# A change to a kernel

A Trainium2 kernel in Tile. Each change is traced through the code before it is run; then its result is given, and at the end why.

## The inputs

From the reference program:

~~~python
D_MODEL = 1024
BATCH = 1
SEQ = 256
DEPTH = 2
CHUNK = 64
N_MIXERS = 2
N_GLA_LAYERS = (DEPTH + 1) // 2
N_LRU_LAYERS = DEPTH // 2
EPS = 1e-6
GLA_HEADS = 4
GLA_DK = D_MODEL // 2 // GLA_HEADS
GLA_DV = D_MODEL // GLA_HEADS
GLA_QK = GLA_HEADS * GLA_DK
GLA_VD = GLA_HEADS * GLA_DV
GLA_GATE_RANK = 16
GLA_GATE_TAU = 16.0
GLA_IN = 2 * GLA_QK + 2 * GLA_VD + GLA_GATE_RANK
LRU_WIDTH = D_MODEL
LRU_BLOCKS = 4
LRU_BLOCK_W = LRU_WIDTH // LRU_BLOCKS
CONV_W = 4
LRU_C = 8.0
N_EXPERTS = 16
N_GROUPS = 4
EXPERTS_PER_GROUP = N_EXPERTS // N_GROUPS
TOP_K = 2
D_EXPERT = 512
kernel_name = "hybrid_gla_rglru_grouped_moe_adaln"
_drawn_inputs = setup_inputs
def setup_inputs(seed: int = 0) -> dict:
    key = jax.random.key(seed)
    ks = iter(jax.random.split(key, 40))
    f32 = jnp.float32
    def nrm(shape, scale):
        return jax.random.normal(next(ks), shape, f32) * scale
    def gain(shape):
        return 1.0 + nrm(shape, 0.05)
    D = D_MODEL
    p = {}
    p["x"] = nrm((BATCH, SEQ, D), 1.0)
    p["c"] = nrm((BATCH, D), 1.0)
    p["gla_w_in"] = nrm((N_GLA_LAYERS, D, GLA_IN), D ** -0.5)
    p["gla_w_gate_up"] = nrm((N_GLA_LAYERS, GLA_GATE_RANK, GLA_QK), GLA_GATE_RANK ** -0.5)
    p["gla_b_gate"] = nrm((N_GLA_LAYERS, GLA_QK), 0.1)
    p["gla_norm_g"] = gain((N_GLA_LAYERS, GLA_DV))
    p["gla_w_out"] = nrm((N_GLA_LAYERS, GLA_VD, D), GLA_VD ** -0.5)
    p["lru_w_in"] = nrm((N_LRU_LAYERS, D, 2 * LRU_WIDTH), D ** -0.5)
    p["lru_conv_w"] = nrm((N_LRU_LAYERS, CONV_W, LRU_WIDTH), CONV_W ** -0.5)
    p["lru_conv_b"] = nrm((N_LRU_LAYERS, LRU_WIDTH), 0.02)
    p["lru_w_r"] = nrm((N_LRU_LAYERS, LRU_BLOCKS, LRU_BLOCK_W, LRU_BLOCK_W), LRU_BLOCK_W ** -0.5)
    p["lru_b_r"] = nrm((N_LRU_LAYERS, LRU_BLOCKS, LRU_BLOCK_W), 0.02)
    p["lru_w_i"] = nrm((N_LRU_LAYERS, LRU_BLOCKS, LRU_BLOCK_W, LRU_BLOCK_W), LRU_BLOCK_W ** -0.5)
    p["lru_b_i"] = nrm((N_LRU_LAYERS, LRU_BLOCKS, LRU_BLOCK_W), 0.02)
    u = jax.random.uniform(next(ks), (N_LRU_LAYERS, LRU_WIDTH), f32, 0.9, 0.999)
    a_base = u ** (1.0 / LRU_C)
    p["lru_lambda"] = jnp.log(a_base) - jnp.log1p(-a_base)
    p["lru_w_out"] = nrm((N_LRU_LAYERS, LRU_WIDTH, D), LRU_WIDTH ** -0.5)
    p["router_w"] = nrm((D, N_EXPERTS), D ** -0.5)
    p["router_bias"] = nrm((N_EXPERTS,), 0.01)
    p["moe_w_gate"] = nrm((DEPTH, N_EXPERTS, D, D_EXPERT), D ** -0.5)
    p["moe_w_up"] = nrm((DEPTH, N_EXPERTS, D, D_EXPERT), D ** -0.5)
    p["moe_w_down"] = nrm((DEPTH, N_EXPERTS, D_EXPERT, D), D_EXPERT ** -0.5)
    p["norm_mix_g"] = gain((DEPTH, D))
    p["norm_ffn_g"] = gain((DEPTH, D))
    p["ada_w"] = nrm((DEPTH, D, 6 * D), 0.5 * D ** -0.5)
    p["ada_b"] = nrm((DEPTH, 6 * D), 0.02)
    p["final_norm_g"] = gain((D,))
    return p
def setup_inputs(seed=0):
    import zlib
    import numpy as np
    out = dict(_drawn_inputs(seed))
    spreads = {}
    factors = {'lru_conv_b': 2.69, 'lru_b_r': 64.0, 'lru_b_i': 8.0}
    for name, (base, spread) in spreads.items():
        noise = np.random.default_rng([zlib.crc32(name.encode()), seed]).standard_normal(out[name].shape)
        drawn = base * np.exp(spread * noise) if base else spread * noise
        out[name] = __import__('jax').numpy.asarray(drawn.astype(out[name].dtype))
    for name, factor in factors.items():
        out[name] = (out[name] * factor).astype(out[name].dtype)
    return out
~~~

## The kernel

This version passes the check below. Parts that the changes do not touch are left out, as marked.

~~~python
from contextlib import ExitStack
import concourse.bass as bass
import concourse.tile as tile
from concourse import mybir
from concourse.bass import ds
F32 = mybir.dt.float32
I32 = mybir.dt.int32
AF = mybir.ActivationFunctionType
OP = mybir.AluOpType
AX = mybir.AxisListType
PSUM = bass.MemoryType.PSUM
P = 128
D = 1024
S = 256
NM = S // P
DE = 512
NE = 16
NG = 4
EPS = 1e-6
BIG = 1e30
FAR = 4096.0
UNITS = [
# ... lines 23 to 25 left out
    [("r", 1, 3), ("r", 8, 1)],
    [("r", 2, 3), ("r", 9, 1)],
    [("r", 3, 2), ("r", 4, 2)],
    [("r", 5, 2), ("r", 6, 2)],
    [("r", 7, 2), ("r", 10, 1), ("r", 11, 1)],
# ... lines 31 to 47 stand in the diff
    def get(self, name):
        assert self.names[self.at] == name, (self.names[self.at], name)
        self.ahead(self.at + self.look)
        t = self.tiles[self.at]
        self.tiles[self.at] = None
        self.at += 1
        return t
def trunk(ctx, tc, I, out):
# ... lines 56 to 79 stand in the diff
    after = cst.tile([P, P], F32, name="after")
    strict = cst.tile([P, P], F32, name="strict")
    chunk = cst.tile([P, 2], F32, name="chunk")
    iot = cst.tile([P, P], F32, name="iot")
    pid = cst.tile([P, 1], F32, name="pid")
    G.iota(iot, pattern=[[1, P]], base=0, channel_multiplier=0, allow_small_or_imprecise_dtypes=True)
    G.iota(pid, pattern=[[0, 1]], base=0, channel_multiplier=1, allow_small_or_imprecise_dtypes=True)
    V.memset(ones, 1.0)
    V.tensor_scalar(ident, iot, pid, None, op0=OP.is_equal)
    V.tensor_scalar(strict, iot, pid, None, op0=OP.is_gt)
# ... lines 90 to 92 left out
    V.tensor_scalar(after, iot, pid, None, op0=OP.is_lt)
    V.memset(after[64:128, 0:64], 0.0)
    half = cst.tile([P, 16], F32, name="half")
    V.memset(half, -0.5)
    utab = cst.tile([P, 8], F32, name="utab")
    G.iota(utab, pattern=[[P, 8]], base=0, channel_multiplier=0, allow_small_or_imprecise_dtypes=True)
    putab = cst.tile([P, 8], F32, name="putab")
    V.tensor_scalar(putab, utab, pid, None, op0=OP.add)
# ... lines 101 to 114 stand in the diff
    G.dma_start(rw.rearrange("p (h j) e -> p h (j e)", j=4), I["router_w"].rearrange("(h p j) e -> p h (j e)", p=P, j=4))
    rows = cst.tile([1, NE], F32, name="rows")
    G.dma_start(rows, I["router_bias"].rearrange("(o e) -> o e", o=1))
    cvr = cst.tile([64, P], F32, name="cvr")
    G.dma_start(cvr[0:32], I["lru_conv_w"][0].rearrange("j (c p) -> (j c) p", p=P))
    G.dma_start(cvr[32:40], I["lru_conv_b"][0].rearrange("(c p) -> c p", p=P))
    G.dma_start(cvr[40:48], I["lru_b_r"][0].rearrange("b (c p) -> (b c) p", p=P))
    G.dma_start(cvr[48:56], I["lru_b_i"][0].rearrange("b (c p) -> (b c) p", p=P))
    G.dma_start(cvr[56:64], I["lru_lambda"][0].rearrange("(c p) -> c p", p=P))
# ... lines 124 to 128 left out
    rb = cst.tile([P, NE], F32, name="rb")
    ps = bank()
# ... lines 131 to 155 left out
    def moe_piece(l, name, kind, i, s):
        src = I[name][l]
# ... lines 158 to 172 left out
    def plan(l, text):
        for n in text.split():
            if n[0] == "a":
                stream.add("a", *ada_pieces(l, int(n[1]), int(n[2])))
            elif n[0] == "A":
                stream.add("a", *ada_pieces(1, int(n[1]), int(n[2])))
            elif n[0] == "i":
                w = (gw_in, lw_in)[l]
                stream.add("i", k_piece(w, 0, int(n[1]) * 512), k_piece(w, 1, int(n[1]) * 512))
            elif n == "r":
                stream.add("r", gate_piece(I["lru_w_r"][0]), gate_piece(I["lru_w_i"][0]))
            elif n == "o":
# ... lines 185 to 205 stand in the diff
                A.copy(d, ps)
# ... lines 207 to 278 stand in the diff
            T.matmul(ps, hT[:, k, m * P:(m + 1) * P], w[k // 4][:, k % 4, :], start=k == 0, stop=k == 7)
        return ps
    def get2():
        return [stream.get("i").rearrange("p (j n) -> p j n", j=4) for _ in range(2)]
    def gla(h, hT):
        ps = bank()
        for k in range(8):
            T.matmul(ps[0:16, 0:S], wa[:, k, :], hT[:, k, :], start=k == 0, stop=k == 7)
        alr = sm.tile([17, S], F32, name="alr", bufs=1)
        V.memset(alr, 1.0)
        V.tensor_copy(alr[0:16], ps[0:16, 0:S])
        wgu = s2("wgu")[0:17]
        G.dma_start(wgu[0:16], I["gla_w_gate_up"][0])
# ... lines 292 to 298 stand in the diff
        for m in range(NM):
            A.copy(v[:, m, 0:512], tok_proj(hT, m, w))
        for m in range(NM):
            ps = bank()
            T.matmul(ps, alr[:, m * P:(m + 1) * P], wgu, start=True, stop=True)
            A.activation(ed[:, m], ps, AF.Abs)
            A.activation(ed[:, m], ed[:, m], AF.Exp, scale=-1.0)
            A.activation(ed[:, m], ed[:, m], AF.Ln, bias=1.0)
            V.scalar_tensor_tensor(la[:, m], ps, 0.0, ed[:, m], op0=OP.min, op1=OP.subtract)
# ... lines 308 to 323 left out
        for m in range(NM):
            ps = tok_proj(hT, m, w)
            for c in range(2):
                V.scalar_tensor_tensor(kd[:, 2 * m + c], ps, chunk[:, c:c + 1], ed[:, m], op0=OP.mult, op1=OP.mult)
        fill(2)
        qT = mid("qT").rearrange("p (h t) -> p h t", h=4)
        w = get2()
        for hd in range(4):
            ps = bank()
# ... lines 333 to 340 stand in the diff
                ps = bank()
                for hh in range(2):
                    hd = 2 * h2 + hh
                    T.matmul(ps[:, hh * 256:(hh + 1) * 256], kd[:, c, hd * P:(hd + 1) * P],
                             v[:, c // 2, hd * 256:(hd + 1) * 256], start=True, stop=True)
                for hh in range(2):
                    hd = 2 * h2 + hh
                    if c == 0:
                        V.tensor_copy(St[c][:, hd], ps[:, hh * 256:(hh + 1) * 256])
                    else:
                        V.scalar_tensor_tensor(St[c][:, hd], St[c - 1][:, hd], gam[:, hd * 4 + c:hd * 4 + c + 1],
                                               ps[:, hh * 256:(hh + 1) * 256], op0=OP.mult, op1=OP.add)
        ngB = sm.tile([P, 256], F32, name="ngB", bufs=1)
# ... lines 354 to 360 stand in the diff
                ps = tok_proj(hT, m, w)
                d = sg[:, m, hf * 512:(hf + 1) * 512]
                A.activation(d, ps, AF.Silu)
                d3 = d.rearrange("p (h n) -> p h n", h=2)
                V.tensor_mul(d3, d3, ngB[:, None, :].to_broadcast([P, 2, 256]))
# ... lines 366 to 372 stand in the diff
            junk = s2("tmp")
            for hd in range(4):
                o = pso[hd // 2][:, (hd % 2) * 256:(hd % 2 + 1) * 256]
                for c in range(2):
                    T.matmul(o[64 * c:64 * c + 64], qT[:, hd, m * P + 64 * c:m * P + 64 * c + 64], St[2 * m + c][:, hd],
                             start=True, stop=True)
# ... lines 379 to 390 stand in the diff
                for j in range(4):
                    k = 4 * b + j
                    T.transpose(ps[:, j * P:(j + 1) * P], sg[:, m, k * P:(k + 1) * P], ident)
                (A.copy if b == 0 else V.tensor_copy)(
                    oT[:, 4 * b:4 * b + 4, m * P:(m + 1) * P], ps.rearrange("p (j t) -> p j t", j=4))
        return oT
    def lru_consts():
        cv = cst.tile([P, 64], F32, name="cv")
        ps = bank()
# ... lines 400 to 407 left out
        A.activation(e, e, AF.Exp, scale=-1.0)
        V.tensor_scalar(s, e, 2.0, None, op0=OP.add)
# ... lines 410 to 412 left out
        V.tensor_scalar(t, q, 2.0 / 17.0, 2.0 / 15.0, op0=OP.mult, op1=OP.add)
        for n in (13, 11, 9, 7, 5, 3, 1):
            V.tensor_mul(t, t, q)
            V.tensor_scalar(t, t, 2.0 / n, None, op0=OP.add)
        V.tensor_mul(t, t, s)
        V.tensor_scalar(q, lam, -1.0, 0.0, op0=OP.mult, op1=OP.max)
        V.tensor_add(t, t, q)
        sp = cst.tile([P, 2, 8], F32, name="sp")
        V.tensor_scalar(sp[:, 0], t, -8.0, None, op0=OP.mult)
# ... lines 422 to 431 stand in the diff
                T.matmul(ps[:, 0:S], w[k // 4][:, k % 4, ct * P:(ct + 1) * P], hT[:, k, :], start=k == 0, stop=k == 7)
            return ps[:, 0:S]
        for cc in range(2):
# ... lines 435 to 452 stand in the diff
                    c = 2 * b + jt
                    ps = bank()
                    for it in range(2):
                        T.matmul(ps[:, 0:S], wg[:, 2 * b + it, jt * P:(jt + 1) * P], xc[:, 2 * b + it, :],
                                 start=it == 0, stop=it == 1)
                    A.activation(dst[:, c], ps[:, 0:S], AF.Sigmoid, bias=cv[:, off + c:off + c + 1])
# ... lines 459 to 465 left out
        fill(2)
        for c in range(8):
            A.activation(r[:, c], r[:, c], AF.Exp, scale=sp[:, 0, c:c + 1])
        for c in range(0, 8, 4):
            A.activation(th[:, c:c + 4], th[:, c:c + 4], AF.Sqrt)
        for c in range(0, 8, 4):
            q = slice(c, c + 4)
            G.tensor_tensor(ig[:, q], ig[:, q], xc[:, q], op=OP.mult)
            V.scalar_tensor_tensor(th[:, q], r[:, q], 1.0, th[:, q], op0=OP.add, op1=OP.mult)
# ... lines 475 to 590 stand in the diff
                for j in range(4):
                    for m in range(NM):
                        hv = h[:, m, :].rearrange("t (b p j) -> t b j p", b=2, j=4)
                        T.matmul(ps[:, j * P:(j + 1) * P], hv[:, b, j, :], oh[:, m], start=m == 0, stop=m == 1)
# ... lines 595 to 600 stand in the diff
            V.tensor_add(wt[:, 0], wt[:, 0], wt[:, 1])
            return wt[:, 0]
        def groups(unit):
            w = min(n for _, _, n in unit)
            w = {1: 1, 2: 2, 4: 4}[w]
            res, at = [], 0
            for i, (_, _, n) in enumerate(unit):
                for q in range(0, n, w):
                    res.append((i, (at + q) * 32, w * 32))
# ... lines 610 to 620 left out
        def down_proj(unit, aT):
            ps = [bank(), bank()]
            for s in range(2):
                w = [stream.get("u").rearrange("p (j n) -> p j n", j=2) for _ in unit]
                for j in range(2):
                    k = 2 * s + j
                    for hf in range(2):
                        for i, p0, n in groups(unit):
                            T.matmul(ps[hf][p0:p0 + n], aT[:, k, p0:p0 + n], w[i][:, j, hf * 512:(hf + 1) * 512],
                                     start=k == 0, stop=k == 3)
            return ps
        def scatter(y, wt):
            for m in range(NM):
                for hf in range(2):
                    sl = slice(hf * 512, (hf + 1) * 512)
# ... lines 636 to 646 stand in the diff
            pu = up_proj(unit, xg)
            act = s2("act")
# ... lines 649 to 655 stand in the diff
            for k in range(4):
                T.transpose(ps[:, k * P:(k + 1) * P], av[:, k // 2, k % 2, :], ident)
            aT = s2("aT").rearrange("p (k t) -> p k t", k=4)
            A.copy(aT, ps.rearrange("p (k t) -> p k t", k=4))
            py = down_proj(unit, aT)
            for hf in range(2):
                sl = slice(hf * 512, (hf + 1) * 512)
                V.tensor_mul(y[:, sl], py[hf], g2[:, sl])
            pend = (y, wt)
            y = yn
        scatter(*pend)
        flag = nc.values_load(R["flag"][0:1, 0:1], min_val=0, max_val=1)
        with tc.If(flag > 0):
# ... lines 669 to 712 stand in the diff
    h, hT = norm_mod(g, s)
# ... lines 714 to 746 stand in the diff
        "router_bias", "moe_w_gate", "moe_w_up", "moe_w_down", "norm_mix_g", "norm_ffn_g", "ada_w", "ada_b",
        "final_norm_g"]
def kernel(**inputs):
    import numpy as np
# ... lines 751 to 763 left out
~~~

## The check

Each version is built for the chip and then run in the instruction-level simulator with its race detector on. The run must end, and the outputs must be finite and agree with the reference within bounds. A version can fail by a data race, a semaphore race, a deadlock, NaN or inf, wrong values, a read of memory that it has not written, or a refusal by the build. The simulator fills memory that was never written with NaN and refuses most reads of bytes that still belong to an earlier tile. Tile gives a tile its slot at its first write; tiles of one tag take their slots in the order in which the code first writes them, while other ready work may be reordered; a deadlock over slots is found when the kernel is built. The race detector takes semaphore waits and drains, with what follows from them, as order. Queue order serves between TensorE's matmuls and transposes, except in the row-tile case below; on another engine it does not order a compute instruction's write after an earlier compute instruction's read, whatever the distance. It also counts as data races, when nothing orders them, two engines on one PSUM bank and 32-partition quadrant, reads included; two matmuls from different row tiles of one tiling mode into one bank and quadrant; and two Pool instructions in which different Q7 cores both read or both write the same 16 partitions, the cores being counted from each operand's start partition. A wait on an engine's compute instruction covers its earlier compute instructions. Most reads of SBUF or PSUM bytes last written under another tensor's name are refused, padding included.

## Change 1, to the kernel above

~~~diff
--- before.py
+++ after.py
@@ -31,17 +31,20 @@
 ]
 NS = 4
 ND = NE - NS
-RING = 12
+SLOTS = 15
 class Stream:
     def __init__(self, pool, look):
         self.pool, self.look = pool, look
         self.fns, self.names, self.tiles = [], [], []
         self.at = 0
+        self.also = {}
     def add(self, name, *fns):
         self.fns.extend(fns)
         self.names.extend([name] * len(fns))
     def ahead(self, n):
         while len(self.tiles) < min(n, len(self.fns)):
+            if len(self.tiles) in self.also:
+                self.also.pop(len(self.tiles))()
             t = self.pool.tile([P, 2048], F32, name="w")
             self.fns[len(self.tiles)](t)
             self.tiles.append(t)
@@ -56,24 +59,22 @@
     nc = tc.nc
     V, A, G, T = nc.vector, nc.scalar, nc.gpsimd, nc.tensor
     cst = ctx.enter_context(tc.tile_pool(name="cst", bufs=1))
-    ring = ctx.enter_context(tc.tile_pool(name="ring", bufs=RING))
+    ring = ctx.enter_context(tc.tile_pool(name="ring", bufs=SLOTS))
     wk = ctx.enter_context(tc.tile_pool(name="wk", bufs=1))
     sm = ctx.enter_context(tc.tile_pool(name="sm", bufs=2))
     pp = ctx.enter_context(tc.tile_pool(name="pp", bufs=8, space=PSUM))
-    stream = Stream(ring, RING)
+    stream = Stream(ring, SLOTS - 4)
     def bank():
         return pp.tile([P, 512], F32, name="ps")
     def big(name):
-        return wk.tile([P, 2080], F32, name="big", tag="big", bufs=4)
+        return ring.tile([P, 2048], F32, name="w")
     def mid(name):
-        return wk.tile([P, 1024], F32, name="mid", tag="mid", bufs=4)
+        return wk.tile([P, 1024], F32, name="mid", tag="mid", bufs=3)
     def s2(name):
-        return sm.tile([P, 512], F32, name="s2", tag="s2", bufs=5)
+        return sm.tile([P, 512], F32, name="s2", tag="s2", bufs=6)
     x = cst.tile([P, NM, D], F32, name="x")
     cond = cst.tile([P, 8], F32, name="cond")
-    G.dma_start(cond, I["c"].rearrange("b (p j) -> p (b j)", j=8))
-    for m in range(NM):
-        A.dma_start(x[:, m, :], I["x"][0, m * P:(m + 1) * P, :])
+    nc.sync.dma_start(cond, I["c"].rearrange("b (p j) -> p (b j)", j=8))
     A.activation(cond, cond, AF.Silu)
     ident = cst.tile([P, P], F32, name="ident")
     ones = cst.tile([P, P], F32, name="ones")
@@ -101,14 +102,19 @@
     desc = cst.tile([P, 16], F32, name="desc")
     V.tensor_scalar(desc, iot[:, 0:16], -1.0, 16.0, op0=OP.mult, op1=OP.add)
     rtab = cst.tile([P, 3, ND], F32, name="rtab")
-    be = cst.tile([P, NE], F32, name="be")
-    ce = cst.tile([P, NE], F32, name="ce")
+    bc = cst.tile([P, 2, NE], F32, name="bc")
+    be, ce = bc[:, 0], bc[:, 1]
+    bc0 = cst.tile([P, 2, NE], F32, name="bc0")
+    V.memset(bc0, 0.0)
     for u, unit in enumerate(UNITS):
         at = 0
         for kind, i, n in unit:
             b, c = (be[:, i:i + 1], ce[:, i:i + 1]) if kind == "s" else (rtab[:, 0, i:i + 1], rtab[:, 1, i:i + 1])
             G.memset(b, float(u * P + at * 32))
             G.memset(c, float(n * 32))
+            if kind == "s":
+                G.memset(bc0[:, 0, i:i + 1], float(u * P + at * 32))
+                G.memset(bc0[:, 1, i:i + 1], float(n * 32))
             at += n
     G.iota(rtab[:, 2, :], pattern=[[1, ND]], base=NS, channel_multiplier=0, allow_small_or_imprecise_dtypes=True)
     rw = cst.tile([P, 8, NE], F32, name="rw")
@@ -185,21 +191,30 @@
                 stream.add("o", *[row_piece(I[("gla_w_out", "lru_w_out")[l]][0], q) for q in range(4)])
             else:
                 stream.add("u", *moe_pieces(l, UNITS[int(n[1])]))
-    plan(0, "a10 a11 a00 a01 i2 i3 a20 i1 a21 a40 i0 a41 i4 a30 a31 i5 a50 a51 o u0 u1 u2 u3 u4 u5 u6 A10 A11 A00 A01 u7")
-    plan(1, "i2 i3 a20 r a21 a40 i0 a41 a30 i1 a31 a50 o a51 u0 u1 u2 u3 u4 u5 u6 u7")
-    def bcast_row(src, dst):
-        r = mid("nrow")[0:1]
+    def load_x():
+        for m in range(NM):
+            nc.sync.dma_start(x[:, m, :], I["x"][0, m * P:(m + 1) * P, :])
+    stream.also[4] = load_x
+    plan(0, "a10 a11 a00 a01 i2 i3 a20 i1 a21 a40 i0 a41 a30 i4 a31 a50 i5 a51 A10 A11 A00 A01 o u0 u1 u2 u3 u4 u5 u6 u7")
+    plan(1, "i2 i3 a20 r a21 a40 i0 a41 a30 i1 a31 a50 a51 o u0 u1 u2 u3 u4 u5 u6 u7")
+    def bcast_row(src):
+        r = s2("row")[0:1]
         G.dma_start(r, src.rearrange("(o n) -> o n", o=1))
-        for hf in range(2):
-            ps = bank()
-            T.matmul(ps, ones[0:1, :], r[:, hf * 512:(hf + 1) * 512], start=True, stop=True)
-            A.copy(dst[:, hf * 512:(hf + 1) * 512], ps)
+        ps = bank()
+        T.matmul(ps, ones[0:1, :], r, start=True, stop=True)
+        d = s2("gain")
+        A.copy(d, ps)
+        return d
     jobs, owed = [], []
+    zb = cst.tile([P, 512], F32, name="zb")
+    V.memset(zb, 0.0)
     def ada(l, which, dst, gain=None):
         jobs.extend((l, which, hf, dst, gain) for hf in range(2))
     def settle():
         while owed:
             acc, d, gain = owed.pop(0)
+            if gain is not None:
+                gain = bcast_row(gain)
             ps = bank()
             T.matmul(ps, ones, acc, start=True, stop=True)
             if gain is None:
@@ -207,72 +222,88 @@
             else:
                 V.scalar_tensor_tensor(d, ps, 1.0, gain, op0=OP.add, op1=OP.mult)
     def fill(n=1):
-        settle()
         for _ in range(min(n, len(jobs))):
             l, which, hf, dst, gain = jobs.pop(0)
             sl = slice(hf * 512, (hf + 1) * 512)
             acc = s2("acc")
             col = which * D + hf * 512
-            ab = s2("ab")[0:1]
-            G.dma_start(ab, I["ada_b"][l:l + 1, col:col + 512])
+            G.dma_start(zb[0:1], I["ada_b"][l:l + 1, col:col + 512])
             for hh in range(2):
                 w = stream.get("a").rearrange("p (j n) -> p j n", j=4)
                 for j in range(4):
                     k = hh * 4 + j
-                    if k == 0:
-                        V.tensor_scalar(acc, w[:, j], cond[:, 0:1], None, op0=OP.mult)
-                    else:
-                        V.scalar_tensor_tensor(acc, w[:, j], cond[:, k:k + 1], acc, op0=OP.mult, op1=OP.add)
-            G.tensor_tensor(acc[0:1], acc[0:1], ab, op=OP.add)
-            owed.append((acc, dst[:, sl], gain[:, sl] if gain is not None else None))
+                    V.scalar_tensor_tensor(acc, w[:, j], cond[:, k:k + 1], acc if k else zb, op0=OP.mult, op1=OP.add)
+            settle()
+            owed.append((acc, dst[:, sl], gain[sl] if gain is not None else None))
     def drain():
         while jobs:
             fill()
         settle()
     def scale_shift(l, i):
-        gB = mid("gB")
-        bcast_row(I["norm_mix_g" if i == 0 else "norm_ffn_g"][l], gB)
-        g = wk.tile([P, D], F32, name="gsc")
-        s = wk.tile([P, D], F32, name="gsh")
-        ada(l, 3 * i + 1, g, gB)
+        g = wk.tile([P, D], F32, name="gsc", bufs=2)
+        s = wk.tile([P, D], F32, name="gsh", bufs=2)
+        ada(l, 3 * i + 1, g, I["norm_mix_g" if i == 0 else "norm_ffn_g"][l])
         ada(l, 3 * i, s)
         return g, s
     def gate_vec(l, i):
         g = wk.tile([P, D], F32, name="gate", bufs=2)
         ada(l, 3 * i + 2, g)
         return g
-    def rstd_of(src, ss, n, width):
-        V.tensor_scalar(ss, ss, 1.0 / width, EPS, op0=OP.mult, op1=OP.add)
-        G.tensor_tensor(ss, ss, half[:, 0:n], op=OP.pow)
+    def stats(m):
+        ss = sm.tile([P, 2], F32, name="ss")
+        junk = s2("junk")
+        for hf in range(2):
+            A.activation(junk, x[:, m, hf * 512:(hf + 1) * 512], AF.Square, scale=1.0 / 32.0,
+                         accum_out=ss[:, hf:hf + 1])
+        r = sm.tile([P, 1], F32, name="rstd")
+        V.scalar_tensor_tensor(r, ss[:, 0:1], EPS, ss[:, 1:2], op0=OP.add, op1=OP.add)
+        G.tensor_tensor(r, r, half[:, 0:1], op=OP.pow)
+        return r
+    def new_h():
+        return wk.tile([P, NM, D], F32, name="h"), wk.tile([P, 8, S], F32, name="hT")
+    def modulate(h, m, r, g, s):
+        for hf in range(2):
+            sl = slice(hf * 512, (hf + 1) * 512)
+            V.scalar_tensor_tensor(h[:, m, sl], x[:, m, sl], r, g[:, sl], op0=OP.mult, op1=OP.mult)
+            V.tensor_add(h[:, m, sl], h[:, m, sl], s[:, sl])
+    def turn_h(h, hT, m):
+        hv = h[:, m, :].rearrange("t (b p j) -> t b j p", b=2, j=4)
+        for b in range(2):
+            ps = bank()
+            for j in range(4):
+                T.transpose(ps[:, j * P:(j + 1) * P], hv[:, b, j, :], ident)
+            (A.copy if b == 0 else V.tensor_copy)(
+                hT[:, 4 * b:4 * b + 4, m * P:(m + 1) * P], ps.rearrange("p (j t) -> p j t", j=4))
     def norm_mod(g, s):
-        h = wk.tile([P, NM, D], F32, name="h")
-        hT = wk.tile([P, 8, S], F32, name="hT")
-        for m in range(NM):
-            ss = sm.tile([P, 1], F32, name="ss")
-            A.activation(h[:, m, :], x[:, m, :], AF.Square, accum_out=ss)
-            rstd_of(None, ss, 1, D)
-            V.scalar_tensor_tensor(h[:, m, :], x[:, m, :], ss, g, op0=OP.mult, op1=OP.mult)
-            V.tensor_add(h[:, m, :], h[:, m, :], s)
-            hv = h[:, m, :].rearrange("t (b p j) -> t b j p", b=2, j=4)
-            for b in range(2):
-                ps = bank()
-                for j in range(4):
-                    T.transpose(ps[:, j * P:(j + 1) * P], hv[:, b, j, :], ident)
-                (A.copy if b == 0 else V.tensor_copy)(
-                    hT[:, 4 * b:4 * b + 4, m * P:(m + 1) * P], ps.rearrange("p (j t) -> p j t", j=4))
+        h, hT = new_h()
+        for m in range(NM):
+            modulate(h, m, stats(m), g, s)
+            turn_h(h, hT, m)
         return h, hT
-    def out_proj(yT, gate):
+    def out_route(yT, gate, g, s):
         w = [stream.get("o").rearrange("p (j n) -> p j n", j=2) for _ in range(4)]
-        for m in range(NM):
-            for hf in range(2):
-                sl = slice(hf * 512, (hf + 1) * 512)
-                ps = bank()
-                for k in range(8):
-                    T.matmul(ps, yT[:, k, m * P:(m + 1) * P], w[k // 2][:, k % 2, sl], start=k == 0, stop=k == 7)
-                tmp = s2("tmp")
-                V.tensor_mul(tmp, ps, gate[:, sl])
-                V.tensor_add(x[:, m, sl], x[:, m, sl], tmp)
-            settle()
+        stream.look = SLOTS - 2
+        h, hT = new_h()
+        R = route_begin()
+        def part(m, hf):
+            sl = slice(hf * 512, (hf + 1) * 512)
+            ps = bank()
+            for k in range(8):
+                T.matmul(ps, yT[:, k, m * P:(m + 1) * P], w[k // 2][:, k % 2, sl], start=k == 0, stop=k == 7)
+            tmp = s2("tmp")
+            V.tensor_mul(tmp, ps, gate[:, sl])
+            V.tensor_add(x[:, m, sl], x[:, m, sl], tmp)
+        part(0, 0)
+        part(0, 1)
+        modulate(h, 0, stats(0), g, s)
+        part(1, 0)
+        turn_h(h, hT, 0)
+        route_tile(R, hT, 0)
+        part(1, 1)
+        modulate(h, 1, stats(1), g, s)
+        turn_h(h, hT, 1)
+        route_tile(R, hT, 1)
+        return h, hT, R
     def tok_proj(hT, m, w):
         ps = bank()
         for k in range(8):
@@ -292,7 +323,7 @@
         G.dma_start(wgu[16:17], I["gla_b_gate"])
         ng = s2("ngr")[0:1, 0:256]
         G.dma_start(ng, I["gla_norm_g"])
-        v = big("v").rearrange("p n -> p n")[:, 0:2048].rearrange("p (m n) -> p m n", m=2)
+        v = big("v").rearrange("p (m n) -> p m n", m=2)
         la = mid("la").rearrange("p (m n) -> p m n", m=2)
         ed = mid("ed").rearrange("p (m n) -> p m n", m=2)
         w = get2()
@@ -333,8 +364,8 @@
             for k in range(8):
                 T.matmul(ps[:, 0:S], w[k // 4][:, k % 4, hd * P:(hd + 1) * P], hT[:, k, :], start=k == 0, stop=k == 7)
             A.activation(qT[:, hd], ps[:, 0:S], AF.Copy, scale=128.0 ** -0.5)
-        fill()
-        Sb = [big("S")[:, 0:2048].rearrange("p (c n) -> p c n", c=2) for _ in range(2)]
+        fill(2)
+        Sb = [big("S").rearrange("p (c n) -> p c n", c=2) for _ in range(2)]
         St = [Sb[c // 2][:, c % 2].rearrange("p (h n) -> p h n", h=4) for c in range(4)]
         for c in range(4):
             for h2 in range(2):
@@ -354,7 +385,7 @@
         ps = bank()
         T.matmul(ps[:, 0:256], ones[0:1, :], ng, start=True, stop=True)
         A.copy(ngB, ps[:, 0:256])
-        sg = big("sg")[:, 0:2048].rearrange("p (m n) -> p m n", m=2)
+        sg = big("sg").rearrange("p (m n) -> p m n", m=2)
         def g_part(hf):
             w = get2()
             for m in range(NM):
@@ -366,7 +397,7 @@
         g_part(0)
         fill(2)
         g_part(1)
-        fill(2)
+        fill(1)
         for m in range(NM):
             pso = [bank(), bank()]
             ss = sm.tile([P, 4], F32, name="ss4")
@@ -379,12 +410,13 @@
             for hd in range(4):
                 o = pso[hd // 2][:, (hd % 2) * 256:(hd % 2 + 1) * 256]
                 A.activation(junk[:, 0:256], o, AF.Square, accum_out=ss[:, hd:hd + 1])
-            rstd_of(None, ss, 4, 256)
+            V.tensor_scalar(ss, ss, 1.0 / 256.0, EPS, op0=OP.mult, op1=OP.add)
+            G.tensor_tensor(ss, ss, half[:, 0:4], op=OP.pow)
             for hd in range(4):
                 o = pso[hd // 2][:, (hd % 2) * 256:(hd % 2 + 1) * 256]
                 d = sg[:, m, hd * 256:(hd + 1) * 256]
                 V.scalar_tensor_tensor(d, o, ss[:, hd:hd + 1], d, op0=OP.mult, op1=OP.mult)
-        oT = big("oT")[:, 0:2048].rearrange("p (k t) -> p k t", k=8)
+        oT = big("oT").rearrange("p (k t) -> p k t", k=8)
         for m in range(NM):
             for b in range(2):
                 ps = bank()
@@ -422,10 +454,8 @@
         V.tensor_scalar(sp[:, 1], t, 4.0, None, op0=OP.mult)
         return cv, sp
     def lru(h, hT, cv, sp):
-        xpb = big("xp")
-        xp = xpb.rearrange("p (c t) -> p c t", c=8)
-        xc = big("xc")[:, 0:2048].rearrange("p (c t) -> p c t", c=8)
-        V.memset(xp[:, :, 0:3], 0.0)
+        xp = big("xp").rearrange("p (c t) -> p c t", c=8)
+        xc = big("xc").rearrange("p (c t) -> p c t", c=8)
         def chan(w, ct):
             ps = bank()
             for k in range(8):
@@ -435,18 +465,17 @@
             w = get2()
             for ct in range(4):
                 c = 4 * cc + ct
-                A.copy(xp[:, c, 3:3 + S], chan(w, ct))
-                V.tensor_scalar(xc[:, c], xp[:, c, 0:S], cv[:, c:c + 1], cv[:, 32 + c:33 + c], op0=OP.mult, op1=OP.add)
+                A.copy(xp[:, c], chan(w, ct))
+                V.tensor_scalar(xc[:, c], xp[:, c], cv[:, 24 + c:25 + c], cv[:, 32 + c:33 + c], op0=OP.mult, op1=OP.add)
                 for j in range(1, 4):
-                    V.scalar_tensor_tensor(xc[:, c], xp[:, c, j:j + S], cv[:, 8 * j + c:8 * j + c + 1], xc[:, c],
-                                           op0=OP.mult, op1=OP.add)
+                    V.scalar_tensor_tensor(xc[:, c, j:], xp[:, c, 0:S - j], cv[:, 24 - 8 * j + c:25 - 8 * j + c],
+                                           xc[:, c, j:], op0=OP.mult, op1=OP.add)
         fill()
         wr = stream.get("r").rearrange("p (b n) -> p b n", b=8)
         wi = stream.get("r").rearrange("p (b n) -> p b n", b=8)
-        r = big("r")[:, 0:2048].rearrange("p (c t) -> p c t", c=8)
-        ig = xpb[:, 0:2048].rearrange("p (c t) -> p c t", c=8)
-        th = big("th")[:, 0:2048].rearrange("p (c t) -> p c t", c=8)
-        gb = h.rearrange("p m (j t) -> p (m j) t", j=4)
+        r = big("r").rearrange("p (c t) -> p c t", c=8)
+        ig = xp
+        th = big("th").rearrange("p (c t) -> p c t", c=8)
         def gates(wg, dst, off):
             for b in range(4):
                 for jt in range(2):
@@ -475,116 +504,116 @@
             V.tensor_mul(th[:, q], th[:, q], ig[:, q])
         for c in range(8):
             V.tensor_tensor_scan(xc[:, c], r[:, c], th[:, c], 0.0, OP.mult, OP.add)
+        gb = big("gb").rearrange("p (c t) -> p c t", c=8)
         for cc in range(2):
             w = get2()
             for ct in range(4):
                 c = 4 * cc + ct
                 A.activation(gb[:, c], chan(w, ct), AF.Gelu_apprx_tanh)
-            fill(2)
+            fill(2 + cc)
         for c in range(0, 8, 4):
             V.tensor_mul(gb[:, c:c + 4], xc[:, c:c + 4], gb[:, c:c + 4])
         return gb
-    def route(l, hT):
+    def rt(name, *shape):
+        return sm.tile([P, *shape], F32, name="r_" + name, bufs=1)
+    def route_begin():
+        A.activation(rt("pre", 1), half[:, 0:1], AF.Sigmoid)
+        return dict(sc=rt("sc", NM, NE), oh=rt("oh", NM, 2, NE), ohs=rt("ohs", NM, NE), wv=rt("wv", NM, 2), ps=bank())
+    def route_tile(R, hT, m):
         ps = bank()
-        for m in range(NM):
-            for k in range(8):
-                T.matmul(ps[:, m * NE:(m + 1) * NE], hT[:, k, m * P:(m + 1) * P], rw[:, k, :], start=k == 0, stop=k == 7)
-        def t(name, *shape):
-            return sm.tile([P, *shape], F32, name="r_" + name, bufs=1)
-        sc, sel = t("sc", NM, NE), t("sel", NM, NE)
-        A.activation(sc.rearrange("p m e -> p (m e)"), ps[:, 0:NM * NE], AF.Sigmoid)
-        V.tensor_add(sel, sc, rb[:, None, :].to_broadcast([P, NM, NE]))
-        s4 = sel.rearrange("p m (g k) -> p (m g) k", k=4)
-        pr, gs = t("pr", NM * NG, 6), t("gs", NM, NG)
+        for k in range(8):
+            T.matmul(ps[:, 0:NE], hT[:, k, m * P:(m + 1) * P], rw[:, k, :], start=k == 0, stop=k == 7)
+        sc, oh, ohs, wv = R["sc"][:, m], R["oh"][:, m], R["ohs"][:, m], R["wv"][:, m]
+        sel, pr, gs, goh = rt("sel", NE), rt("pr", NG, 6), rt("gs", NG), rt("goh", NG)
+        A.activation(sc, ps[:, 0:NE], AF.Sigmoid)
+        V.tensor_add(sel, sc, rb)
+        s4 = sel.rearrange("p (g k) -> p g k", k=4)
         V.tensor_add(pr[:, :, 0:3], s4[:, :, 0:3], s4[:, :, 1:4])
         V.tensor_add(pr[:, :, 3:5], s4[:, :, 0:2], s4[:, :, 2:4])
         V.tensor_add(pr[:, :, 5:6], s4[:, :, 0:1], s4[:, :, 3:4])
-        V.tensor_reduce(gs.rearrange("p m g -> p (m g)"), pr, axis=AX.X, op=OP.max)
-        def first_max(src, n, dst, name):
-            mx = t("mx" + name, NM)
+        V.tensor_reduce(gs, pr, axis=AX.X, op=OP.max)
+        def first_max(src, n, dst):
+            mx = rt("mx", 1)
             V.tensor_reduce(mx, src, axis=AX.X, op=OP.max)
-            V.tensor_tensor(dst, src, mx[:, :, None].to_broadcast([P, NM, n]), op=OP.is_equal)
-            V.tensor_mul(dst, dst, desc[:, None, 16 - n:16].to_broadcast([P, NM, n]))
+            V.scalar_tensor_tensor(dst, src, mx, desc[:, 16 - n:16], op0=OP.is_equal, op1=OP.mult)
             V.tensor_reduce(mx, dst, axis=AX.X, op=OP.max)
-            V.tensor_tensor(dst, dst, mx[:, :, None].to_broadcast([P, NM, n]), op=OP.is_equal)
-        goh = t("goh", NM, NG)
-        first_max(gs, NG, goh, "g")
+            V.tensor_scalar(dst, dst, mx, None, op0=OP.is_equal)
+        first_max(gs, NG, goh)
         V.tensor_scalar(goh, goh, BIG, -BIG, op0=OP.mult, op1=OP.add)
-        V.tensor_tensor(s4, s4, goh.rearrange("p m g -> p (m g)")[:, :, None].to_broadcast([P, NM * NG, 4]), op=OP.add)
-        oh = t("oh", 2, NM, NE)
-        first_max(sel, NE, oh[:, 0], "a")
+        V.tensor_tensor(s4, s4, goh[:, :, None].to_broadcast([P, NG, 4]), op=OP.add)
+        first_max(sel, NE, oh[:, 0])
         V.scalar_tensor_tensor(sel, oh[:, 0], -4.0 * BIG, sel, op0=OP.mult, op1=OP.add)
-        first_max(sel, NE, oh[:, 1], "b")
-        ohs = t("ohs", NM, NE)
+        first_max(sel, NE, oh[:, 1])
         V.tensor_add(ohs, oh[:, 0], oh[:, 1])
-        ps = bank()
-        T.matmul(ps[:, 0:NE], strict, ohs[:, 0], start=True, stop=True)
-        T.matmul(ps[:, NE:2 * NE], ones, ohs[:, 0], start=True, stop=False)
-        T.matmul(ps[:, NE:2 * NE], strict, ohs[:, 1], start=False, stop=True)
-        T.matmul(ps[:, 2 * NE:3 * NE], ones, ohs[:, 0], start=True, stop=False)
-        T.matmul(ps[:, 2 * NE:3 * NE], ones, ohs[:, 1], start=False, stop=True)
-        pw, wv, den = t("pw", 2, NM, NE), t("wv", 2, NM), t("den", NM)
-        for c in range(2):
-            V.tensor_mul(pw[:, c], oh[:, c], sc)
-        V.tensor_reduce(wv.rearrange("p c m -> p (c m)"), pw.rearrange("p c m e -> p (c m) e"), axis=AX.X, op=OP.add)
-        V.tensor_add(den, wv[:, 0], wv[:, 1])
-        V.reciprocal(den, den)
-        V.tensor_mul(wv, wv, den[:, None, :].to_broadcast([P, 2, NM]))
-        cnt = t("cnt", 3, NE)
-        V.tensor_copy(cnt.rearrange("p a e -> p (a e)"), ps[:, 0:3 * NE])
-        key, cmp, rank = t("key", ND), t("cmp", ND, ND), t("rank", ND)
-        V.scalar_tensor_tensor(key, cnt[:, 2, NS:], 16.0, desc[:, NS:], op0=OP.mult, op1=OP.add)
+        ps = R["ps"]
+        if m == 0:
+            T.matmul(ps[:, 0:NE], strict, R["ohs"][:, 0], start=True, stop=True)
+        else:
+            T.matmul(ps[:, NE:2 * NE], ones, R["ohs"][:, 0], start=True, stop=False)
+            T.matmul(ps[:, NE:2 * NE], strict, R["ohs"][:, 1], start=False, stop=True)
+            T.matmul(ps[:, 2 * NE:3 * NE], ones, R["ohs"][:, 0], start=True, stop=False)
+            T.matmul(ps[:, 2 * NE:3 * NE], ones, R["ohs"][:, 1], start=False, stop=True)
+    def slots(R, tab, name):
+        pos = R["ps"][:, 0:2 * NE].rearrange("p (m e) -> p m e", m=NM)
+        ov, sl = rt("ov" + name, NM, NE), rt("sl", NM, NE)
+        pw, sv, su = rt("pw", NM, 2, NE), rt("sv" + name, NM * 2), rt("su" + name, NM * 2, 8)
+        V.tensor_tensor(ov, pos, tab[:, 1, None, :].to_broadcast([P, NM, NE]), op=OP.is_ge)
+        V.tensor_tensor(sl, pos, tab[:, 0, None, :].to_broadcast([P, NM, NE]), op=OP.add)
+        V.scalar_tensor_tensor(sl, ov, FAR, sl, op0=OP.mult, op1=OP.add)
+        V.tensor_tensor(pw, R["oh"], sl[:, :, None, :].to_broadcast([P, NM, 2, NE]), op=OP.mult)
+        V.tensor_reduce(sv, pw.rearrange("p m c e -> p (m c) e"), axis=AX.X, op=OP.add)
+        V.tensor_tensor(su, sv[:, :, None].to_broadcast([P, 4, 8]), utab[:, None, :].to_broadcast([P, 4, 8]),
+                        op=OP.subtract)
+        return ov, sv, su
+    def route_end(l, R):
+        cnt = rt("cnt", NE)
+        V.tensor_copy(cnt, R["ps"][:, 2 * NE:3 * NE])
+        key, cmp, rank = rt("key", ND), rt("cmp", ND, ND), rt("rank", ND)
+        V.scalar_tensor_tensor(key, cnt[:, NS:], 16.0, desc[:, NS:], op0=OP.mult, op1=OP.add)
         V.tensor_tensor(cmp, key[:, None, :].to_broadcast([P, ND, ND]), key[:, :, None].to_broadcast([P, ND, ND]),
                         op=OP.is_gt)
         V.tensor_reduce(rank, cmp, axis=AX.X, op=OP.add)
         V.tensor_tensor(cmp, rank[:, :, None].to_broadcast([P, ND, ND]),
                         iot[:, None, 0:ND].to_broadcast([P, ND, ND]), op=OP.is_equal)
-        prod = t("prod", ND, ND)
-        for i, dst in ((0, be), (1, ce)):
-            V.tensor_mul(prod, cmp, rtab[:, i, None, :].to_broadcast([P, ND, ND]))
-            V.tensor_reduce(dst[:, NS:], prod, axis=AX.X, op=OP.add)
+        prod, ordf = rt("prod", ND, ND), rt("ordf", ND)
         V.tensor_mul(prod, cmp.rearrange("p e r -> p r e"), rtab[:, 2, None, :].to_broadcast([P, ND, ND]))
-        ordf = t("ordf", ND)
         V.tensor_reduce(ordf, prod, axis=AX.X, op=OP.add)
         ordi = sm.tile([1, ND], I32, name="r_ordi")
         V.tensor_copy(ordi, ordf[0:1])
         order[l] = ordi
-        sl, ov = t("sl", NM, NE), t("ov", NM, NE)
-        V.tensor_add(sl, cnt[:, 0:2], be[:, None, :].to_broadcast([P, NM, NE]))
-        V.tensor_tensor(ov, cnt[:, 0:2], ce[:, None, :].to_broadcast([P, NM, NE]), op=OP.is_ge)
-        V.scalar_tensor_tensor(sl, ov, FAR, sl, op0=OP.mult, op1=OP.add)
-        sv = t("sv", 2, NM)
-        for c in range(2):
-            V.tensor_mul(pw[:, c], oh[:, c], sl)
-        V.tensor_reduce(sv.rearrange("p c m -> p (c m)"), pw.rearrange("p c m e -> p (c m) e"), axis=AX.X, op=OP.add)
-        su = t("su", 4, 8)
-        V.tensor_tensor(su, sv.rearrange("p c m -> p (c m)")[:, :, None].to_broadcast([P, 4, 8]),
-                        utab[:, None, :].to_broadcast([P, 4, 8]), op=OP.subtract)
-        fl = t("fl", 2)
-        ovf = t("ovf", NE)
-        V.tensor_tensor(ovf, cnt[:, 2], ce, op=OP.is_gt)
-        V.tensor_reduce(fl[:, 0:1], ovf, axis=AX.X, op=OP.max)
+        for i, dst in ((0, be), (1, ce)):
+            V.tensor_mul(prod, cmp, rtab[:, i, None, :].to_broadcast([P, ND, ND]))
+            V.tensor_reduce(dst[:, NS:], prod, axis=AX.X, op=OP.add)
+        ov, sv, su = slots(R, bc, "")
+        pw, den, wv = rt("pw", NM, 2, NE), rt("den", NM), R["wv"]
+        V.tensor_tensor(pw, R["oh"], R["sc"][:, :, None, :].to_broadcast([P, NM, 2, NE]), op=OP.mult)
+        V.tensor_reduce(wv.rearrange("p m c -> p (m c)"), pw.rearrange("p m c e -> p (m c) e"), axis=AX.X, op=OP.add)
+        V.tensor_add(den, wv[:, :, 0], wv[:, :, 1])
+        V.reciprocal(den, den)
+        V.tensor_mul(wv, wv, den[:, :, None].to_broadcast([P, NM, 2]))
+        ovf, fl = rt("ovf", NE), rt("fl", 1)
+        V.tensor_tensor(ovf, cnt, ce, op=OP.is_gt)
+        V.tensor_reduce(fl, ovf, axis=AX.X, op=OP.max)
         fli = sm.tile([1, 1], I32, name="r_fli")
         V.tensor_copy(fli, fl[0:1, 0:1])
         dg = mid("dg").rearrange("p (q t) -> p q t", q=8)
         for q in range(8):
-            src = (sv if q < 4 else wv)[:, (q // 2) % 2, q % 2:q % 2 + 1]
+            c, m = (q // 2) % 2, q % 2
+            src = sv[:, 2 * m + c:2 * m + c + 1] if q < 4 else wv[:, m, c:c + 1]
             V.tensor_scalar(dg[:, q], ident, src, None, op0=OP.mult)
         sr = mid("sr")
         for q in range(2):
             ps = bank()
             T.matmul(ps, ones, dg[:, 4 * q:4 * q + 4].rearrange("p q t -> p (q t)"), start=True, stop=True)
             A.copy(sr[:, q * 512:(q + 1) * 512], ps)
-        return dict(oh=oh, wv=wv, ov=ov, su=su, sr=sr.rearrange("p (q t) -> p q t", q=4), flag=fli)
-    def moe(l, h, hT, g2, mids=None):
-        R = route(l, hT)
-        su, sr = R["su"], R["sr"]
-        def prepare(u):
+        R.update(ov=ov, su=su, sr=sr.rearrange("p (q t) -> p q t", q=4), flag=fli)
+    def moe(l, h, hT, R, g2):
+        def prepare(u, su):
             xy = big("xy")
             oh = sm.tile([P, NM, P], F32, name="onehot")
             for m in range(NM):
-                V.tensor_scalar(oh[:, m], iot, su[:, m, u:u + 1], None, op0=OP.is_equal)
-                V.scalar_tensor_tensor(oh[:, m], iot, su[:, 2 + m, u:u + 1], oh[:, m], op0=OP.is_equal, op1=OP.add)
+                V.tensor_scalar(oh[:, m], iot, su[:, 2 * m, u:u + 1], None, op0=OP.is_equal)
+                V.scalar_tensor_tensor(oh[:, m], iot, su[:, 2 * m + 1, u:u + 1], oh[:, m], op0=OP.is_equal, op1=OP.add)
             xg = xy[:, 0:D].rearrange("p (j t) -> p j t", j=8)
             for b in range(2):
                 ps = bank()
@@ -595,6 +624,7 @@
                 A.copy(xg[:, 4 * b:4 * b + 4].rearrange("p j t -> p (j t)"), ps)
             return xg, xy[:, D:2 * D]
         def weigh(u):
+            sr = R["sr"]
             wt = s2("wt").rearrange("p (c t) -> p c t", c=2)
             for c in range(2):
                 V.scalar_tensor_tensor(wt[:, c], sr[:, c], putab[:, u:u + 1], sr[:, 2 + c], op0=OP.is_equal, op1=OP.mult)
@@ -636,11 +666,10 @@
                     ps = bank()
                     T.matmul(ps, wt[:, m * P:(m + 1) * P], y[:, sl], start=True, stop=True)
                     V.tensor_add(x[:, m, sl], x[:, m, sl], ps)
-        xg, y = prepare(0)
+        xg, y = prepare(0, slots(R, bc0, "0")[2])
+        route_end(l, R)
         pend = None
         for u, unit in enumerate(UNITS):
-            if mids and u in mids:
-                mids[u]()
             pg = up_proj(unit, xg)
             if pend:
                 scatter(*pend)
@@ -649,7 +678,7 @@
             A.activation(act, pg, AF.Silu)
             V.tensor_mul(act, act, pu)
             if u + 1 < len(UNITS):
-                xg, yn = prepare(u + 1)
+                xg, yn = prepare(u + 1, R["su"])
             wt = weigh(u)
             ps = bank()
             av = act.rearrange("t (b p j) -> t b j p", b=2, j=2)
@@ -669,44 +698,54 @@
             co = sm.tile([P, NM, NE], F32, name="o_co", bufs=1)
             c2 = sm.tile([P, NM, NE], F32, name="o_c2", bufs=1)
             for m in range(NM):
-                V.tensor_scalar(co[:, m], R["oh"][:, 0, m], R["wv"][:, 0, m:m + 1], None, op0=OP.mult)
-                V.scalar_tensor_tensor(c2[:, m], R["oh"][:, 1, m], R["wv"][:, 1, m:m + 1], co[:, m],
+                V.tensor_scalar(co[:, m], R["oh"][:, m, 0], R["wv"][:, m, 0:1], None, op0=OP.mult)
+                V.scalar_tensor_tensor(c2[:, m], R["oh"][:, m, 1], R["wv"][:, m, 1:2], co[:, m],
                                        op0=OP.mult, op1=OP.add)
             V.tensor_mul(co, c2, R["ov"])
             with tc.For_i(0, NE, 1) as e:
-                def load(name, n, j):
-                    ws = []
-                    for q in range(2):
-                        t = big("ow")[:, 0:2048]
-                        nc.sync.dma_start(t, I[name][l][ds(e, 1), q * n:(q + 1) * n, :]
-                                          .rearrange("o (p j) n -> (o p) (j n)", j=j))
-                        ws.append(t.rearrange("p (j n) -> p j n", j=j))
-                    return ws
+                def load(name, n, j, q):
+                    t = big("ow")
+                    nc.sync.dma_start(t, I[name][l][ds(e, 1), q * n:(q + 1) * n, :]
+                                      .rearrange("o (p j) n -> (o p) (j n)", j=j))
+                    return t.rearrange("p (j n) -> p j n", j=j)
                 cc = sm.tile([P, NM], F32, name="o_cc", bufs=1)
                 V.tensor_copy(cc[:, :, None], co[:, :, ds(e, 1)])
-                wg, wu = load("moe_w_gate", 512, 4), load("moe_w_up", 512, 4)
-                acts = []
+                pgu = []
+                for name in ("moe_w_gate", "moe_w_up"):
+                    pm = [bank() for _ in range(NM)]
+                    for q in range(2):
+                        w = load(name, 512, 4, q)
+                        for m in range(NM):
+                            for j in range(4):
+                                k = 4 * q + j
+                                T.matmul(pm[m], hT[:, k, m * P:(m + 1) * P], w[:, j], start=k == 0, stop=k == 7)
+                    pgu.append(pm)
+                aTs = []
                 for m in range(NM):
-                    pg, pu = tok_proj(hT, m, wg), tok_proj(hT, m, wu)
                     act = s2("act")
-                    A.activation(act, pg, AF.Silu)
-                    V.tensor_mul(act, act, pu)
-                    acts.append(act)
-                wd = load("moe_w_down", 256, 2)
-                for m in range(NM):
+                    A.activation(act, pgu[0][m], AF.Silu)
+                    V.tensor_mul(act, act, pgu[1][m])
                     ps = bank()
-                    av = acts[m].rearrange("t (b p j) -> t b j p", b=2, j=2)
+                    av = act.rearrange("t (b p j) -> t b j p", b=2, j=2)
                     for k in range(4):
                         T.transpose(ps[:, k * P:(k + 1) * P], av[:, k // 2, k % 2, :], ident)
                     aT = s2("aT").rearrange("p (k t) -> p k t", k=4)
                     A.copy(aT, ps.rearrange("p (k t) -> p k t", k=4))
+                    aTs.append(aT)
+                py = [[bank() for _ in range(2)] for _ in range(NM)]
+                for q in range(2):
+                    w = load("moe_w_down", 256, 2, q)
+                    for m in range(NM):
+                        for hf in range(2):
+                            for j in range(2):
+                                k = 2 * q + j
+                                T.matmul(py[m][hf], aTs[m][:, k], w[:, j, hf * 512:(hf + 1) * 512],
+                                         start=k == 0, stop=k == 3)
+                for m in range(NM):
                     for hf in range(2):
                         sl = slice(hf * 512, (hf + 1) * 512)
-                        py = bank()
-                        for k in range(4):
-                            T.matmul(py, aT[:, k], wd[k // 2][:, k % 2, sl], start=k == 0, stop=k == 3)
                         tmp = s2("tmp")
-                        V.scalar_tensor_tensor(tmp, py, cc[:, m:m + 1], g2[:, sl], op0=OP.mult, op1=OP.mult)
+                        V.scalar_tensor_tensor(tmp, py[m][hf], cc[:, m:m + 1], g2[:, sl], op0=OP.mult, op1=OP.mult)
                         V.tensor_add(x[:, m, sl], x[:, m, sl], tmp)
     g, s = scale_shift(0, 0)
     drain()
@@ -714,33 +753,28 @@
     g1 = gate_vec(0, 0)
     g, s = scale_shift(0, 1)
     g2 = gate_vec(0, 1)
+    gn, sn = scale_shift(1, 0)
     oT = gla(h, hT)
-    out_proj(oT, g1)
+    drain()
     cv, sp = lru_consts()
-    h, hT = norm_mod(g, s)
-    nxt = {}
-    def ahead():
-        nxt.update(gs=scale_shift(1, 0))
-        drain()
-    moe(0, h, hT, g2, {len(UNITS) - 1: ahead})
-    g, s = nxt["gs"]
-    h, hT = norm_mod(g, s)
+    h, hT, R = out_route(oT, g1, g, s)
+    moe(0, h, hT, R, g2)
+    stream.look = SLOTS - 4
+    h, hT = norm_mod(gn, sn)
     g1 = gate_vec(1, 0)
     g, s = scale_shift(1, 1)
     g2 = gate_vec(1, 1)
     yT = lru(h, hT, cv, sp)
-    out_proj(yT, g1)
     drain()
-    h, hT = norm_mod(g, s)
-    moe(1, h, hT, g2)
-    fg = mid("fg")
-    bcast_row(I["final_norm_g"], fg)
+    h, hT, R = out_route(yT, g1, g, s)
+    moe(1, h, hT, R, g2)
+    fg = [bcast_row(I["final_norm_g"][hf * 512:(hf + 1) * 512]) for hf in range(2)]
     o = mid("o"), mid("o")
     for m in range(NM):
-        ss = sm.tile([P, 1], F32, name="ss")
-        A.activation(o[m], x[:, m, :], AF.Square, accum_out=ss)
-        rstd_of(None, ss, 1, D)
-        V.scalar_tensor_tensor(o[m], x[:, m, :], ss, fg, op0=OP.mult, op1=OP.mult)
+        r = stats(m)
+        for hf in range(2):
+            sl = slice(hf * 512, (hf + 1) * 512)
+            V.scalar_tensor_tensor(o[m][:, sl], x[:, m, sl], r, fg[hf], op0=OP.mult, op1=OP.mult)
         (nc.sync if m == 0 else A).dma_start(out[0, m * P:(m + 1) * P, :], o[m])
 _INS = ["x", "c", "gla_w_in", "gla_w_gate_up", "gla_b_gate", "gla_norm_g", "gla_w_out", "lru_w_in", "lru_conv_w",
         "lru_conv_b", "lru_w_r", "lru_b_r", "lru_w_i", "lru_b_i", "lru_lambda", "lru_w_out", "router_w",
~~~

### Trace

1. The hunks in order.
- Ring: 12 slots become 15, the look becomes 11, and `also` fires a callback at an index.
- `big` now draws from the ring tag "w"; `mid` goes 4 to 3, `s2` 5 to 6. `x` loads through the `also[4]` callback.
- `be`/`ce` become views of `bc`; new table `bc0`. Plans are reordered; `bcast_row` goes by 512-column halves.
- `fill` seeds from `zb`; `settle` runs late. `gsc`/`gsh` get two buffers.
- New `stats`, `modulate`, `turn_h`; `out_route` interleaves projection, norm and routing, with look 13 afterwards.
- `gla` and `lru`: fill counts, convolution without padding, `gb` in the ring.
- Routing: per token tile, one long-lived bank `R["ps"]`; `slots` called twice.
- `moe`: `prepare(0, ...)` before `route_end`. Fallback loop: one weight tile at a time. Main body: order of calls.

2. Space, per partition. Ring +24576, big −33280 (4 × 8320), mid −4096, s2 +2048, gsc/gsh +8192, zb +2048, bc0 +128: −384. Routing tiles gain `ov0`, `su0`, `sv0`, `pre`, `rstd` and lose halves of `pr` and `sel`, two thirds of `cnt` and two `mx` tiles, so about even. The total does not grow noticeably.

3. Can the shared ring deadlock? Here a prefetch that waits for a slot harms nothing unless it or a later tile of the tag is needed to free one. So the count is taken at each first write of a big tile. `get` loads up to `at + 11`, then advances: one current tile and 10 ahead; after `get2`, 12 live.
- `v`: 12 + 1 = 13. `kd` (its allocation is left out; 4 × 512 columns, at most one big tile): 12 + v + kd = 14.
- `S`, `S`: 10 ahead + v + kd + 2 = 14.
- `sg`, first written in `g_part(0)` after `get2`: 12 + S + S + sg = 15. Exactly full, not over, since the last `kd` and `v` reads are the state matmuls before it.
- `oT`: 10 + sg + oT = 12. Four "o" gets: oT + 3 + 11 = 15.

4. Ring in `moe`. `prepare(0)`: 10 ahead + 1. Afterwards look 13 leaves 12 ahead. At `prepare(u + 1)` the previous `y` was consumed by `scatter(*pend)` and the unit's up weights by `up_proj`: 12 + xy(u) + new = 14. In the 3-entry last unit, prefetches may wait during the gets, but the tiles needed stand earlier in the order. In the fallback, 12 live stream tiles leave 3 slots and each `ow` dies after its matmuls. No cycle.

5. Ring in `lru`. The start inherits 12 ahead; the second `get` asks for `at + 11`, already present, so 12 live; xp 13, xc 14. At `r`: wr, wi, 10 ahead, xp, xc, r = 15. `th`: at most wi + 10 + xp + xc + r + th = 15. `gb`: r, th and ig end before it, so 12 + xc + gb = 14. This closes.

6. Plan against calls, layer 0. Jobs: a20 a21, a40 a41 a30 a31, a50 a51, A10 A11 A00 A01. Fills: one in the unprinted part after i3 (plan puts a20 there), then `fill(2)` a21 a40, `fill(2)` a41 a30, `fill(2)` a31 a50, `fill(1)` a51, `drain()` the A pieces, then o. Layer 1: a20; r; a21 a40; i0; a41 a30; i1; `fill(2 + cc)` = 3 gives a31 a50 a51; o. Both match.

7. Adaptive vectors. `acc = w*cond + zb` at k = 0, with row 0 of `zb` holding the bias and the other rows zero from `V.memset(zb, 0.0)`; the ones matmul counts the bias once. The next bias DMA overwrites row 0 after the earlier read, and Tile tracks that. Is anything read before it is settled? `drain()` precedes the first `norm_mod` and both `out_route` calls; `gn`, `sn` settle in the layer 0 drain. g(0,1) and gn fill the two `gsc` slots; g(1,1) comes after both are dead.

8. `s2` slots. In a gla fill: `ngr`, previous acc, new acc, row, gain = 5 of 6. At the end: row, two gains, junk fit. `mid` with 3: formerly `gB` was held from before `gla` until a41 settled, past the `qT` write, so the other mids fitted in 3 there; routing needs `dg` and `sr`, the tail two `o`. No stall.

9. Norm: `scale=1.0 / 32.0` squared gives 1/1024, so the two partial sums add to the mean; EPS is added once, then pow −0.5. gla keeps its 1/256 form. Values agree.

10. Convolution. Old tap j read x[t + j − 3] with column 8j. New lag j uses column 24 − 8j, reading `xp[:, c, 0:S - j]` into `xc[:, c, j:]`. Lag 3 uses column c, lag 0 column 24 + c. The first tokens omit absent terms, which were zero padding. `ig = xp` is overwritten only after the convolution reads, a tracked dependency.

11. `R["ps"]`. At m = 0 columns 0:16 are finished. At m = 1 `start=True` clears bits over the bank, not data, as the Trainium skill's PSUM page states, and each group closes before the next opens. Columns 0:16 keep their data. VectorE reads follow in `slots` and `route_end`, with one PSUM input each. The bank is held while others rotate; the peak in `moe` stays below 8, and in the fallback `pm` takes 4 plus a transpose bank, then `py` 4. By then `R["ps"]` is dead.

12. Does `route_tile(R, hT, 0)` read unwritten bytes? It reads token columns 0:128, which `turn_h(h, hT, 0)` wrote in both halves. `ohs[:, 1]` is read only at m = 1. `oh`, `sc` and `ohs` are complete before `slots`. The `first_max` chain keeps compare, times desc, max, compare, with `desc[12:16]` = 4..1 for groups.

13. `prepare(0)` with `bc0`. Dynamic experts have base 0 and capacity 0, so `ov` = 1 and the slot is at least 4096, outside unit 0; static ones have their true base. This needs unit 0 to be static. Its line is left out, but in the passing version 11 tiles from u0 on were prefetched before `order[0]` existed, which a dynamic entry in u0 would have required. Now only 10 are, and look 13 first acts in `up_proj`, after `route_end`. The suspicion closes as far as the printed lines reach.

14. Layout of `sv`, `wv`, `su`. `sv` index 2m + c; `prepare` reads `su[:, 2 * m]` and `2 * m + 1`. `dg`: q = 0..3 gives (c, m) = (0,0), (0,1), (1,0), (1,1), so after the split into four 256-token rows, `sr[:, c]` is the slot and `sr[:, 2 + c]` the weight. The fallback's `R["oh"][:, m, c]`, `R["wv"][:, m, c:c + 1]` agree. The dynamic columns of `bc` are written in `route_end` before `slots(R, bc, "")`.

15. Fallback: `pm[m]` accumulates k 0..7 over two weight tiles, in separate banks; `py[m][hf]` over k 0..3. `hT` is still live in both layers.

16. x load: the callback fires while tile 4 is prefetched at the first `get`, before `norm_mod` reads x. The final gains are slices of a one-dimensional source. Both hold.

17. Weighing. No fault was found. The riskiest new accesses are the `sg` and `r` first writes, which fill all 15 slots; `stream = Stream(ring, SLOTS - 4)` and, for `r`, `stream.look = SLOTS - 4` after `moe(0, h, hT, R, g2)` keep them at exactly 15. The remaining doubt is the unprinted unit 0 and the unprinted gla and lru lines. The forecast is a pass.

Verdict before the run: it passes the check (chance of passing: 83 in 100).

### Result

The version deadlocked.

~~~text
DeadlockException: Deadlock detected!
Tile w_2492 (needed by I-2468, BassTileConditionalBlock from kernel.py::697) is waiting for a slot of tag 'w' (without tag= or offset=, a tile's tag is its name) of pool 'ring' (bufs=15); only 12 of that tag's slots are held (by w_2336, w_2338, w_2340, w_2358, w_2360, w_2362, w_2396, w_2398, w_2400, w_2418, w_2420, w_2422), but this control-flow block can't start until as many are free as its body uses.
If the tiles on a line above must be live at the same time, raise bufs= for their tag or give some of them another tag.
  line 794, in kernel: with tile.TileContext(nc) as tc, ExitStack() as ctx:
~~~

## Trying a fix

The conditional block `tc.If(flag > 0)`, through w_2492, cannot start: 12 slots of tag 'w' are held, so 3 of 15 are free, fewer than its body uses. The body calls `load` six times, and each `big("ow")` is a separate ring tile since `big` moved onto "w"; likely six slots are asked for at once. In layer 0 look 13 leaves 12 prefetched tiles after the last `get`. They are for layer 1, read only after the block, and so cannot be freed before it. Returning an `ow` slot inside the body does not help an entry claim. A repair must cap the claim at 3. Reusing two tiles per iteration does so and keeps the prefetch depth, which a smaller look would give up, and needs no new space.

~~~diff
--- before.py
+++ after.py
@@ -704,6 +704,7 @@
             V.tensor_mul(co, c2, R["ov"])
             with tc.For_i(0, NE, 1) as e:
+                ow = [big("ow") for _ in range(2)]
                 def load(name, n, j, q):
-                    t = big("ow")
+                    t = ow[q]
                     nc.sync.dma_start(t, I[name][l][ds(e, 1), q * n:(q + 1) * n, :]
                                       .rearrange("o (p j) n -> (o p) (j n)", j=j))
~~~

The body now names two ring tiles, so 12 + 2 = 14 of 15 slots. Each reload of `ow[q]` is a tracked write after the matmuls that read its previous weights, and no load depends on a later one. Space is unchanged. The `s2` and `ps` tags are also used heavily in the body, but nothing seems held there at entry. The residual risk is a hidden later fault in layer 1, where `r` and `th` fill all 15 slots. Chance of passing: 80 in 100.

The patched version passed the check.

The pass confirms that a body with two ring tiles fits beside the prefetched ones; it does not show that six was the earlier claim, and no chip ran it. "A repair must cap the claim at 3" is too strong: a lower `stream.look` before the block, or storage outside tag "w", could also serve. The patch cures the deadlock, keeps the shared ring and gives up prefetching more than two fallback weight tiles.

## Why change 1 failed

The deciding rule comes from the message: the block cannot start until as many slots are free as its body uses, while the readers of the 12 held tiles stand after it. Before the change, `big` had its own tag in `wk` with `bufs=4`. The stream could not occupy those four slots, so the six loads could rotate through them.

On a chip. The build stops while the instructions are being ordered, so no program exists and nothing reaches a chip.

The trace in hindsight. Step 4 went wrong: "In the fallback, 12 live stream tiles leave 3 slots and each `ow` dies after its matmuls. No cycle." The count of 3 was right, but it was assumed that the body may rotate its tiles through whatever is free, as straight-line code does. That the body stands inside `tc.If`, which Tile schedules as a unit, was not weighed.

Moving `big` into the ring removed the protection of a separate tag, and no step compared the two arrangements.

Step 15 checked only banks, accumulation and `hT` in the fallback. Step 17 ranked the first writes of `sg` and `r` as riskiest, though neither stopped the patched version; the block was the place where the ring ran short. The runs showed no second fault.

To carry over. When a tag used inside a `tc.If` body is merged with a prefetch ring, compare the slots that the body uses as a whole with the slots left by tiles whose readers come after the block. Do not count only the tiles live at one moment inside it.
